# A change to a kernel

A Trainium2 kernel in raw Bass. Each change is traced through the code before it is run; then its result is given, and at the end why.

## The inputs

From the reference program:

~~~python
D_MODEL = 1024
BATCH = 1
SEQ = 256
DEPTH = 2
N_META = 16
EPS = 1e-6
GATE_CLAMP = 1.0 - 1e-6
CONV_DIM = D_MODEL // 2
CONV_K = 31
MLA_HEADS = D_MODEL // 128
Q_RANK = D_MODEL // 4
KV_RANK = D_MODEL // 8
NOPE_DIM = 64
ROPE_DIM = 32
V_DIM = 64
QK_DIM = NOPE_DIM + ROPE_DIM
ROPE_BASE = 10000.0
Q_BLOCK = 128
HGRN_HEADS = D_MODEL // 256
HGRN_DK = 128
HGRN_DV = (D_MODEL // 2) // HGRN_HEADS
HGRN_CHUNK = 64
D_FF = 4 * D_MODEL
N_BRANCH = 3
SPLIT_SIZES = (
    2 * CONV_DIM,
    Q_RANK,
    KV_RANK,
    ROPE_DIM,
    HGRN_HEADS * HGRN_DK,
    HGRN_HEADS * HGRN_DK,
    HGRN_HEADS * HGRN_DV,
    HGRN_HEADS * HGRN_DV,
    N_BRANCH * D_MODEL,
)
SPLIT_POINTS = tuple(int(s) for s in np.cumsum(SPLIT_SIZES)[:-1])
N_IN = int(sum(SPLIT_SIZES))
DEEPNORM_ALPHA = (2.0 * DEPTH) ** 0.25
DEEPNORM_BETA = (8.0 * DEPTH) ** -0.25
LN_EPS = 1e-5
N_ATTN_HEADS = 8
REL_BUCKETS = 32
REL_MAX_DIST = 2048
A_HEADS = 8
A_HEAD_DIM = D_MODEL // 16
A_BLOCK = 128
def setup_inputs(seed=0):
    out = dict(first_inputs(seed))
    for name, value in second_inputs(seed + 1).items():
        if name != "x":
            out[name + "_2"] = value
    return out
def setup_inputs(seed=0):
    import zlib
    import numpy as np
    out = dict(_drawn_inputs(seed))
    spreads = {}
    factors = {'conv_ln_b': 4.386,
     'q_a_norm_g': 3.512,
     'q_norm_g': 3.492,
     'k_norm_g': 3.84,
     'rel_bias_2': 4.632,
     'ab_conv_2': 2.825,
     'ab_head_norm_2': 34.105,
     'c_gate_b_2': 8.0,
     'c_cmp_pos_2': 4.663,
     'moe_br_g_2': 7.07,
     'moe_br_e_2': 26.068}
    for name, (base, spread) in spreads.items():
        noise = np.random.default_rng([zlib.crc32(name.encode()), seed]).standard_normal(out[name].shape)
        drawn = base * np.exp(spread * noise) if base else spread * noise
        out[name] = jnp.asarray(drawn.astype(out[name].dtype))
    for name, factor in factors.items():
        out[name] = (out[name] * factor).astype(out[name].dtype)
    return out
~~~

## The kernel

This version passes the check below. Parts that the changes do not touch are left out, as marked.

~~~python
from contextlib import ExitStack
import numpy as np
import concourse.bass as bass
from concourse import mybir
F32 = mybir.dt.float32
F32R = mybir.dt.float32r
I32 = mybir.dt.int32
ALU = mybir.AluOpType
ACT = mybir.ActivationFunctionType
AX = mybir.AxisListType
D = 1024
KT = D // 128
# ... lines 13 to 32 left out
NEXP, EH = 16, D // 2
GROUP = NEXP // 4
EXPERT_CHUNKS = 12
GROUP_ROWS = GROUP * EXPERT_CHUNKS * 128
NEG = -1e30
A_SCALE, C_SCALE = 64 ** -0.5, 128 ** -0.5
CHUNK = 1024
RING = 4
ROUTED_RING = 6
SPLIT = 4
# ... lines 43 to 57 left out
def weight_stream(i):
# ... lines 59 to 61 left out
        at = np.cumsum([0, 1024, 256, 128, 32, 512, 512, 512, 512, 3072])
        conv, cq, ckv, rope, hq, hf, hi, hg, gate = (w[:, at[j] : at[j + 1]] for j in range(9))
# ... lines 64 to 82 left out
    part = lambda j: w[:, 512 * j : 512 * j + 512]
    out += [feature_chunks(part(0)), feature_chunks(part(1)), token_chunks(part(2))]
    out += [feature_chunks(part(3)), feature_chunks(part(4)), token_chunks(part(5)), feature_chunks(part(6))]
    out += [feature_chunks(i["ab_w_out_2"][0])]
    moe = lambda l: experts(i["moe_w_gate_2"][l], i["moe_w_up_2"][l], i["moe_w_down_2"][l])
    out += [moe(0)]
# ... lines 89 to 96 left out
    out += [padded(w2), feature_chunks(i["c_w_out_2"][0]), moe(1)]
# ... lines 98 to 104 left out
    at, out = 0, {}
# ... lines 106 to 116 left out
CONSTS, NCONST = layout([
    ("ident", 128), ("flip", 128), ("ones", 128), ("causal", 528), ("logcount", 256), ("tri", SB),
    ("cos", T), ("sin", T), ("bucket", 384), ("rank", 4), ("pick", 31), ("eps", 2)])
# ... lines 120 to 122 left out
        at, n = PARAMS[name]
# ... lines 124 to 149 left out
        at = PARAMS[f"rbias{l}"][0]
# ... lines 151 to 161 left out
def constants():
    out = np.zeros((128, NCONST), np.float32)
    def put(name, a, row=0):
        at, n = CONSTS[name]
# ... lines 166 to 184 left out
    put("pick", np.tile(np.eye(31)[15], (128, 1)))
    put("eps", np.tile([EPS, LN_EPS], (128, 1)))
    put("rank", np.tile([4.0, 3.0, 2.0, 1.0], (128, 1)))
    return out
class Lane:
    def __init__(self, eng, step):
        self.eng, self.step, self.count = eng, step, {}
    def __call__(self, ins, sem=None):
        sem = sem or self.step
        n = self.count[sem.name] = self.count.get(sem.name, 0) + 1
        ins.then_inc(sem, 1)
        self.eng.wait_ge(sem, n)
class Splits:
    def __init__(self):
# ... lines 199 to 204 stand in the diff
        if routed:
            m = len(self.routed) % ROUTED_RING
            slot = m if m >= RING else (len(self.slot) - len(self.routed) + m) % RING
            self.routed[n] = routed
        before = self.last.get(slot)
        self.slot.append(slot)
        self.before.append(before)
        self.turn.append(1 if before is None else self.turn[before] + 1)
        self.last[slot] = n
    def limit(self, mark):
        begun, n = self.marks[mark]
        count = min(begun - 1 + SPLIT, len(self.chunks))
        while count and self.chunks[count - 1] > n - 2 + RING and self.before[self.chunks[count - 1]] not in self.known:
            count -= 1
        return count
class Follower:
    def __init__(self, splits, split):
        self.splits, self.split, self.next, self.paused = splits, split, 0, False
        self.ceilings = [splits.first["moe", l, "gate", 0, 0] for l in range(2)] + [len(splits.chunks)]
    def __call__(self, mark):
        while not self.paused and self.next < min(self.splits.limit(mark), self.ceilings[0]):
            self.one()
    def one(self):
        self.split(self.next, self.splits.chunks[self.next])
        self.next += 1
    def to(self, n):
        while self.next < n:
            self.one()
class Banks:
# ... lines 234 to 254 left out
    def freed(self, key):
        return self.free[self.of[key][0]]
    def await_read(self, eng, key):
        b, n = self.of[key]
        eng.wait_ge(self.free[b], n + 1)
def build_program(nc, stream, params, consts, x_in, out, scratch):
    n_chunks = stream.shape[0] // 128
    with ExitStack() as ctx:
# ... lines 263 to 265 left out
        def sem(name):
            if name not in sems:
                sems[name] = ctx.enter_context(nc.semaphore(name))
            return sems[name]
        ring = sb("ring", RING, CHUNK)
        W_HI = sb("W_HI", SPLIT, CHUNK, dtype=F32R)
        W_LO = sb("W_LO", SPLIT, CHUNK, dtype=F32R)
# ... lines 273 to 283 left out
        size = 212000 // 4 - ((RING + 2 * SPLIT) * CHUNK + 5 * KT * T + 8 * TP + NPAR + NCONST + 16 * 256 + 2 * TP + 264 + 120 + 64)
# ... lines 285 to 292 left out
        with ExitStack() as parts:
# ... lines 294 to 298 left out
            for l in range(DEPTH):
                width = T - first_column(l)
                row = -(-width // 64) * 64
                with ExitStack() as phase:
                    for tile, name, n in ((F1_HI, "F1_HI", FH), (F1_LO, "F1_LO", FH), (FN_HI, "FN_HI", KT), (FN_LO, "FN_LO", KT)):
                        tile.append(sb(f"{name}{l}", n, row, dtype=F32R, stack=phase)[:, :, :width])
                    F1.append(sb(f"F1{l}", 4, width, stack=phase))
                    assert 2 * (KT + FH) * row + 4 * width <= size
            with ExitStack() as phase:
# ... lines 308 to 316 left out
                SLOTG = sb("SLOTG", 3 * GROUP, stack=phase)
# ... lines 318 to 381 left out
        VC = at_region(2, 128)
        CG = at_region(2, 24)
        BLK = [b.rearrange("p (i n) -> p i n", i=32) for b in (at_region(960), MIX[:, :, :].rearrange("p k t -> p (k t)")[:, :960])]
        CHID = BC
        def par(name, rows=128):
            at, n = PARAMS[name]
            return PAR[:rows, at : at + n]
        def cst(name, lo=0, n=None, rows=128):
            at, w = CONSTS[name]
            return CST[:rows, at + lo : at + lo + (w if n is None else n)]
        def ones(k, m):
            return cst("ones", 0, m, k)
        ident = lambda k: cst("ident", 0, k, k)
        HT = XT[:, :, N_META:T]
# ... lines 396 to 402 stand in the diff
            return ring[:, s, :] if s < RING else SQ[:, CHUNK * (s - RING) : CHUNK * (s - RING) + CHUNK]
        block = ctx.enter_context(nc.Block())
        SCHEDULE = schedule()
        @block.tensor
        def _(pe):
            state = {"n": 0, "held": None, "release": []}
            keys = {}
            def filled(done):
                splits.marks[keys.pop(done.name)] = (len(splits.chunks), state["n"])
            def mm(dst, w, x, start=True, stop=True, done=None):
                if isinstance(w, tuple):
                    mm(dst, w[0], x[0], start, False)
                    mm(dst, w[0], x[1], False, False)
                    mm(dst, w[1], x[0], False, stop, done)
                    return
                ins = nc.tensor.matmul(dst, w, x, start=start, stop=stop, skip_group_check=True)
                if done is not None:
                    ins.then_inc(done, 1)
                    filled(done)
                elif state["release"]:
                    ins.then_inc(state["release"].pop(0), 1)
            def turn(dst, src, k, done=None):
                ins = nc.tensor.transpose(dst, src, ident(k))
                if done is not None:
                    ins.then_inc(done, 1)
# ... lines 428 to 434 stand in the diff
                state["release"] += [state["held"]] if state["held"] is not None else []
                state["held"] = split_used if split else w_used
# ... lines 437 to 443 stand in the diff
            def take(*key, bank=None):
                dst = banks.take(pe, key, bank)
                keys[banks.filled(key).name] = key
                return dst, banks.filled(key)
            def project(key, x, n=T, chunks=1, ready=None):
                dst, done = take(*key)
                for c in range(chunks):
                    w = chunk(isinstance(x(0), tuple))
                    for k in range(KT):
                        last = c == chunks - 1 and k == KT - 1
                        if ready is not None:
                            ready(8 * c + k)
                        mm(dst[:, :n], columns(w, 128 * k, 128), x(8 * c + k), c + k == 0, last, done if last else None)
            def tokens(key, x, tiles):
                dsts = [take(*key, i) for i in range(len(tiles))]
                for c in range(4):
                    w = chunk(isinstance(x(0, 0, 128), tuple))
                    splits.marks[(*key, "chunks")] = (len(splits.chunks), state["n"])
                    for i, (lo, n) in enumerate(tiles):
                        for k in range(2):
                            last = c == 3 and k == 1
                            mm(dsts[i][0][:n, :], x(2 * c + k, lo, n), columns(w, 512 * k, 512),
                               c + k == 0, last, dsts[i][1] if last else None)
            def half_projects(key, x, n, parts=range(4), ready=None):
                for c in parts:
                    w = chunk(isinstance(x(0), tuple))
# ... lines 470 to 483 left out
            def start():
                dst, done = take("bucket_bias")
                mm(dst[:HEADS, :384], PAR[:BUCKETS, PARAMS["rel"][0] : PARAMS["rel"][0] + HEADS], cst("bucket", rows=BUCKETS), done=done)
# ... lines 487 to 492 left out
            def till(name, before):
                return lambda k: pe.wait_ge(sem(name), before + k + 1)
# ... lines 495 to 561 left out
            def row_sums(key, x, rows, heads, lo=0, hi=None):
# ... lines 563 to 565 left out
                for h in range(lo, heads if hi is None else hi):
                    mm(dst[:heads, :T], cst("pick", 15 - h, heads, rows), x(h), h == 0, h == heads - 1, done if h == heads - 1 else None)
            def spread(key, row, rows, heads, roots):
                dst, done = take(*key)
                mm(dst[:rows, :T], ident(heads)[:, row : row + 1].to_broadcast([heads, rows]), roots[:heads, :T], done=done)
# ... lines 571 to 582 left out
            def mla_q(l):
                pe.wait_ge(sem("latents"), 2 * l + 1)
                for g in range(2):
                    w = chunk()
# ... lines 587 to 590 left out
            def mla_kv(l):
                pe.wait_ge(sem("latents"), 2 * l + 2)
                w = chunk()
# ... lines 594 to 646 left out
            def ff2(l, half):
                at = first_column(l)
                for m in range(KT):
                    project(("ff2", l, half, m), lambda k: (F1_HI[l][:, k, :], F1_LO[l][:, k, :]), T - at, chunks=2,
# ... lines 651 to 681 left out
            def a_scores(h):
# ... lines 683 to 685 left out
                rows = slice(64 * (h % 2), 64 * (h % 2) + 64)
                for i in range(2):
                    dst, done = take("a", h, i)
                    mm(dst[:, : 128 * i + 128], AQ[rows, h // 2, 128 * i : 128 * i + 128], AK[rows, h // 2, : 128 * i + 128], done=done)
            def turn_probs(key, ready, count, p):
                pe.wait_ge(sem(ready), count)
# ... lines 692 to 727 left out
            def y_out(l):
                def ready(k):
                    if l:
                        banks.await_read(pe, ("c_pv", k))
                    elif k < 4:
# ... lines 733 to 740 left out
            def mean_part(r, k):
# ... lines 742 to 744 left out
                banks.await_read(pe, ("moe", r // 2, "total", k // 2) if r % 2 else ("y_out", r // 2, k))
# ... lines 746 to 752 left out
            def router_rows(l):
# ... lines 754 to 762 left out
                pe.wait_ge(sem("before"), l + 1)
# ... lines 764 to 768 left out
                    dst, done = take("router", l, i, bank=i)
                    turn(dst[:, :20], LOGITS[:, 128 * i : 128 * i + 128], 20, done)
            def token_rows(l, i):
                for h in range(2):
                    dst, done = take("x_tok", l, i, h, bank=4 + 2 * i + h)
                    for k in range(4):
                        pe.wait_ge(sem("ln_done"), KT * 2 * l + 4 * h + k + 1)
                        turn(dst[:, 128 * k : 128 * k + 128], HT[:, 4 * h + k, 128 * i : 128 * i + 128], 128, done if k == 3 else None)
            def order(l):
                pe.wait_ge(sem("group_chosen"), l + 1)
                dst, done = take("counts", l, bank=2)
                mm(dst[:, 0:8], ones(128, 128), MS[:, 32:40])
                mm(dst[:, 8:16], BEF[:, :], MS[:, 32:40], done=done)
                for i in range(2):
                    token_rows(l, i)
# ... lines 784 to 790 stand in the diff
                pe.wait_ge(sem("expert_gates"), 2 * l + 2)
                dst, done = take("gates_turned", l, bank=4)
                for i in range(2):
                    turn(dst[:4, 128 * i : 128 * i + 128], SM[:, 232 + 4 * i : 236 + 4 * i], 128, done if i else None)
            def gates_spread(l):
                banks.await_read(pe, ("gates_turned", l))
                for p in range(2):
                    dst, done = take("gate_rows", l, p, bank=6 + p)
                    for j in range(2):
                        mm(dst[:, 256 * j : 256 * j + 256], ident(4)[:, 2 * p + j : 2 * p + j + 1].to_broadcast([4, 128]), GATT[:4, :], done=done if j else None)
            def gather(l, k):
                if k == 0:
                    pe.wait_ge(sem("slots_chosen"), l + 1)
                    for i in range(2):
                        for h in range(2):
                            banks.await_read(pe, ("x_tok", l, i, h))
                for p, tile in enumerate((XK_HI, XK_LO)):
                    dst, done = take("gathered", l, p, k, bank=4 + (2 * k + p) % 4)
# ... lines 809 to 821 left out
            def wide(l, part, e, c):
                bank = {"gate": 0 if e < 2 else 4, "up": 6 if e else 2}[part]
                outs = [again("moe", l, part, e, q) if c else take("moe", l, part, e, q, bank=bank + q) for q in range(2)]
                w = expert_chunk(l, part, e, c)
                for k in range(2):
                    if (part, e) == ("gate", 0):
                        pe.wait_ge(sem("x_split"), KT * (2 * l + 2) + 2 * c + k + 1)
                    for j in range(4):
                        dst, done = outs[j // 2]
                        last = c == 3 and k == 1
                        mm(dst[:, 256 * (j % 2) : 256 * (j % 2) + 256], columns(w, 512 * k + 128 * j, 128), x_parts(2 * c + k),
                           c + k == 0 and j % 2 == 0, last, done if last and j % 2 else None)
            def total(l, q):
                return banks.tile(("moe", l, "total", q)), banks.filled(("moe", l, "total", q))
            def wide_down(l, e, c):
                if e + c == 0:
                    for q in range(4):
                        take("moe", l, "total", q, bank=4 + q)
                w = expert_chunk(l, "down", e, c)
                pe.wait_ge(sem("hidden"), 2 * (GROUP * l + e) + c // 2 + 1)
                hi, lo = hidden_parts[e]
                for m in range(KT):
                    mm(total(l, m // 2)[0][:, 256 * (m % 2) : 256 * (m % 2) + 256], columns(w, 128 * m, 128), (hi[:, c, :], lo[:, c, :]),
                       e + c == 0 and m % 2 == 0, False)
            def rows(l, part, e, c):
                s = e // GROUP - 1
                key = ("moe", l, part, e)
                dst, done = again(*key) if c else take(*key, bank=(0, 2)[part == "up"])
                w = expert_chunk(l, part, e, c)
                for k in range(2):
                    at = slice(128 * s, 128 * s + 128)
                    last = c == 3 and k == 1
                    mm(dst[:, :], (XG_HI[:, 2 * c + k, at], XG_LO[:, 2 * c + k, at]), columns(w, 512 * k, 512), c + k == 0, last, done if last else None)
            def rows_turn(l, e):
                banks.await_read(pe, ("moe", l, "up", e))
                dst, done = take("moe", l, "turned", e, bank=2)
                for c in range(4):
                    turn(dst[:, 128 * c : 128 * c + 128], HS[:, 128 * c : 128 * c + 128], 128, done if c == 3 else None)
            def rows_down(l, e, c):
                s, first = e // GROUP - 1, e % GROUP + c == 0
                outs = [take("moe", l, "rows", s, h, bank=1 + 2 * h) if first else again("moe", l, "rows", s, h) for h in range(2)]
                w = expert_chunk(l, "down", e, c)
                if c == 0:
                    banks.await_read(pe, ("moe", l, "turned", e))
                for h, (dst, done) in enumerate(outs):
                    last = e % GROUP == GROUP - 1 and c == 3
                    mm(dst[:, :], (HS_HI[:, c, :], HS_LO[:, c, :]), columns(w, 512 * h, 512), first, last, done if last else None)
            def scatter(l, s):
                for m in range(KT):
                    if m % 4 == 0:
                        banks.await_read(pe, ("moe", l, "rows", s, m // 4))
# ... lines 873 to 876 left out
            def moe_lead(l):
                splits.marks["moe", l, "start"] = (len(splits.chunks), state["n"])
                for c in range(4):
                    wide(l, "gate", 0, c)
                for c in range(4):
                    wide(l, "up", 0, c)
# ... lines 883 to 888 left out
                for c in range(4):
                    wide(l, "gate", 1, c)
# ... lines 891 to 905 left out
            def compress(s):
                pe.wait_ge(sem("blocks"), s + 1)
                dst, done = take("c_hidden", s)
                for c in range(8):
                    w = chunk()
# ... lines 911 to 913 left out
            def compress2():
                w = chunk()
# ... lines 916 to 971 left out
            steps = locals()
            for name, *args in SCHEDULE:
                if name in steps:
                    steps[name](*args)
                splits.marks["step", name, *args] = (len(splits.chunks), state["n"])
            splits.known = frozenset(splits.chunks)
# ... lines 978 to 985 left out
        def _(act):
            lane = Lane(act, sem("scalar_step"))
            def split(s, n):
                act.wait_ge(arrived[splits.slot[n]], 16 * splits.turn[n])
                if s >= SPLIT:
                    act.wait_ge(split_used, s - SPLIT + 1)
                lane(nc.scalar.activation(W_HI[:, s % SPLIT, :], ring_slot(n), ACT.Copy), split_hi)
            follow = Follower(splits, split)
            def fn(dst, src, f, sem_=None, **kw):
                lane(nc.scalar.activation(dst, src, f, **kw), sem_)
            def fn_free(dst, src, f, key, **kw):
                nc.scalar.activation(dst, src, f, **kw).then_inc(banks.freed(key), 1)
                banks.await_read(act, key)
                follow(key)
            def wait_bank(*key):
                return banks.await_(act, key)
            def evacuate(key, dst, n=T, f=ACT.Copy, rows=128, **kw):
                fn_free(dst, wait_bank(*key)[:rows, :n], f, key, **kw)
            def root(key, dst, n, count, rows=128, eps=0):
                evacuate(key, dst, n, ACT.Sqrt, rows, scale=1.0 / count, bias=cst("eps", eps, 1, rows))
# ... lines 1006 to 1018 left out
            def norm(r):
                if r == 0:
                    act.wait_ge(sem("x_loaded"), 16)
                for k in range(KT):
                    if r % 2:
                        banks.await_read(act, ("mix_out", r // 2, k))
                    elif r:
# ... lines 1026 to 1043 left out
            def hgrn_rows(l):
                for i, (_, n) in enumerate(TOK1):
                    evacuate(("hi_rows", l, i), HV[:n, i, :], 512, rows=n)
# ... lines 1047 to 1055 left out
            def gate(l, b, m):
                if b == 2:
                    banks.await_read(act, ("branch", l, 0, m))
                elif l:
# ... lines 1060 to 1096 left out
            def mla_q(l):
                for h in range(HEADS):
                    evacuate(("q", l, h), QH[:QK, h, :], rows=QK)
            def mla_kv(l):
                for h in range(HEADS):
                    evacuate(("k", l, h), KH[:NOPE, h, :], rows=NOPE)
                for i, (_, n) in enumerate(TOK1):
                    evacuate(("v", l, i), MV[:n, i, :], 512, rows=n)
# ... lines 1105 to 1140 left out
            def ff2(l, half):
                for m in range(KT):
                    wait_bank("ff2", l, half, m)
                    follow(("ff2", l, half, m))
# ... lines 1145 to 1158 left out
            def y_chunks():
                follow.paused = False
                follow.to(splits.marks["step", "y_out", 0][0] - (KT - 1) + 2)
# ... lines 1162 to 1180 left out
            def turned(key, dst, before):
                src = wait_bank(*key)
                if before is not None:
                    wait_bank(*before)
# ... lines 1185 to 1189 left out
            def b_scores(h):
                if h == 0:
                    follow.paused = True
# ... lines 1193 to 1229 left out
            def abreast(l, *step):
                follow.to(min(splits.marks["step", step[0], l, *step[1:]][0] + SPLIT - 1, splits.first["moe", l, "last"] + 1))
            def moe_lead(l):
                first = lambda part, e, c=0: splits.first["moe", l, part, e, c]
                ahead = SPLIT - 1
                follow.to(first("gate", 0) + 2)
                x_tok_high(l, 0)
                follow.to(first("gate", 0) + 3)
                x_tok_high(l, 1)
                follow.to(first("gate", 0) + 5)
# ... lines 1240 to 1245 left out
                follow.to(first("up", 0) + ahead)
                for q in range(2):
                    evacuate(("moe", l, "gate", 0, q), SGM[:, 2 * q : 2 * q + 2, :], 512, ACT.Silu)
                for k in range(KT):
                    follow.to(first("up" if k < 4 else "gate", k // 4, k % 4) + 1 + ahead)
# ... lines 1251 to 1255 left out
                    evacuate(("gathered", l, 0, k), XG_HI[:, k, :], 384)
                    if k == 1:
                        evacuate(("gates_turned", l), GATT[:4, :], 256, rows=4)
# ... lines 1259 to 1262 left out
            def gate_out(l, e):
                for q in range(2):
                    act.wait_ge(sem("hidden"), 2 * (GROUP * l + e - 1) + q + 1)
                    evacuate(("moe", l, "gate", e, q), SGM[:, 2 * q : 2 * q + 2, :], 512, ACT.Silu)
            def wide(l, part, e, c):
                if (part, c) == ("gate", 3):
                    abreast(l, "wide", part, e, c)
                    gate_out(l, e)
            def rows(l, part, e, c):
                if (part, c) == ("gate", 3):
                    abreast(l, "rows", part, e, c)
                    evacuate(("moe", l, "gate", e), SGB[:, :], 512, ACT.Silu)
            def rows_turn(l, e):
                abreast(l, "rows_turn", e)
                fn(HS_HI[:, :, :], wait_bank("moe", l, "turned", e)[:, :].rearrange("p (c n) -> p c n", c=4), ACT.Copy, sem("rows_hi"))
            def rows_down(l, e, c):
                if (e % GROUP, c) == (GROUP - 1, 3):
                    abreast(l, "rows_down", e, c)
                    s = e // GROUP - 1
                    for h in range(2):
                        src = wait_bank("moe", l, "rows", s, h)[:, :].rearrange("p (c n) -> p c n", c=4)
                        fn(slot_rows(XG_HI, s)[:, 4 * h : 4 * h + 4, :], src, ACT.Copy, sem("rows_out_hi"))
            def moe_done(l):
                follow.to(splits.first["moe", l, "last"] + 1)
                follow.ceilings.pop(0)
            def c_in():
# ... lines 1289 to 1294 left out
                follow(("c_v", "chunks"))
# ... lines 1296 to 1306 left out
            def compress2():
                for s in range(2):
                    src = wait_bank("c_hidden_turned", s)[:, :64].rearrange("p (j n) -> p j n", j=2)[:, :, :30]
                    fn_free(CHID[:, 2 * s + 1, :64].rearrange("p (j n) -> p j n", j=2)[:, :, :30], src, ACT.Copy, ("c_hidden_turned", s))
                    for g in range(1 + s):
                        if s == 0:
                            evacuate(("c_cmp", s, g), KC[:, :], 30)
                        else:
                            evacuate(("c_cmp", s, g), VC[:15, g, :], 128, rows=15)
            def c_scores(h):
                for part, pieces in enumerate((((0, 1), (0, 2)), ((1, 1), (1, 2)), ((0, 0), (1, 0)))):
                    c_exps(h, 6 + 3 * (h - 3) + part + 1, pieces)
# ... lines 1319 to 1333 left out
            def c_turn_windows(h):
                before = ("c_pv", h - 2) if h >= 2 else None
                for b in range(2):
                    turned(("c_turned", h, b), PT[2 * (h % 2) + b], before)
            def c_turn_compressed(h):
                evacuate(("c_turned", h, 2), PCT[h % 2][:15, :], 256, rows=15)
            def c_values(h):
                fn(X_HI[:, h, :], wait_bank("c_pv", h)[:, :256], ACT.Copy, sem("c_high"))
                follow(("c_pv", h))
            steps = locals()
            for name, *args in SCHEDULE:
                follow.paused = name in ("blocks", "compress", "compress2", "c_windows", "c_compressed", "c_norm_windows", "c_turn_windows")
                if name in steps:
                    steps[name](*args)
                follow(("step", name, *args))
        @block.vector
# ... lines 1350 to 1355 stand in the diff
            def tt(dst, a, b, op, done=None):
                lane(nc.vector.tensor_tensor(dst, a, b, op), done)
            def ts(dst, a, s1, s2, op0, op1=None, done=None):
                ins = nc.vector.tensor_scalar(dst, a, s1, s2, op0) if op1 is None else nc.vector.tensor_scalar(dst, a, s1, s2, op0, op1)
                lane(ins, done)
            def stt(dst, a, s, b, op0, op1, done=None):
                lane(nc.vector.scalar_tensor_tensor(dst, a, s, b, op0, op1), done)
            def ttr(dst, a, b, op0, op1, init, acc, done=None):
                lane(nc.vector.tensor_tensor_reduce(dst, a, b, 1.0, init, op0, op1, acc), done)
            def wait_bank(*key):
                return banks.await_(dve, key)
            def free(ins, *key):
                ins.then_inc(banks.freed(key), 1)
                banks.await_read(dve, key)
                follow(key)
            def split_tile(hi, lo, x, done):
                lane(nc.vector.tensor_copy(hi, x))
                tt(lo, x, hi.bitcast(F32), ALU.subtract, done)
            def mean(key, dst, n, count):
                src = wait_bank(*key)
                free(nc.vector.tensor_scalar(dst, src[:, :n], 1.0 / count, None, ALU.mult), *key)
# ... lines 1377 to 1383 left out
            def start():
# ... lines 1385 to 1391 left out
                tt(ST[:, 8:12], l0, ST[:, 16:20], ALU.subtract)
                tt(ST[:, 12:16], l1, ST[:, 16:20], ALU.subtract, sem("lower_bound_args"))
# ... lines 1394 to 1399 left out
                tt(ST[:, 20:24], ST[:, 8:12], ST[:, 8:12], ALU.subtract)
                tt(ST[:, 24:28], ST[:, 12:16], ST[:, 8:12], ALU.subtract)
# ... lines 1402 to 1408 left out
            def bias():
                for g in range(4):
                    src = wait_bank("bias", g)[:, :].rearrange("p (h c) -> p h c", h=2)
                    mask = bc(cst("causal", 128, 256)[:, None, :], [128, 2, 256])
                    count = bc(cst("logcount")[:, None, :], [128, 2, 256])
                    tt(BIAS_C[:, 2 * g : 2 * g + 2, :], src, mask, ALU.add)
                    free(nc.vector.tensor_tensor(BIAS_A[:, 2 * g : 2 * g + 2, :], src, count, ALU.add), "bias", g)
# ... lines 1416 to 1442 left out
            def conv_norm(l):
                mean(("conv_mean", l), MU[:, :T], T, 512)
                tt(CO[:, :, :], CO[:, :, :], bc(MU[:, None, :T], [128, 4, T]), ALU.subtract, sem("conv_centered"))
# ... lines 1446 to 1461 left out
            def hgrn_prep(l):
# ... lines 1463 to 1477 left out
                tt(k4, bc(s4[:, :, 0:1], [128, 4 * TP // SS, SS]), s4, ALU.subtract, sem("strip_args"))
# ... lines 1479 to 1582 left out
            def ff1(l, half):
                for m in range(FH * half, FH * half + FH):
                    follow(("ff1", l, m))
# ... lines 1586 to 1593 left out
            def b_gates():
# ... lines 1595 to 1599 left out
                stt(ROWS[:4, 6, :], ROWS[:4, 3, :], 0.0, ROWS[:4, 5, :], ALU.min, ALU.subtract)
                lane(nc.vector.tensor_tensor_scan(ROWS[:4, 7, :], bc(cst("ones", 0, 1, 4), [4, 256]), ROWS[:4, 6, :], 0.0, ALU.mult, ALU.add))
                tt(ROWS[:4, 0, :], ROWS[:4, 4, :], ROWS[:4, 7, :], ALU.subtract)
# ... lines 1603 to 1622 left out
            def masked_max(key, p, src, bias_, acc, first=None):
                if first is not None:
                    wait_bank(*first)
# ... lines 1626 to 1643 left out
            def b_scores(h):
                if h == 0:
                    follow.paused = True
# ... lines 1647 to 1667 left out
            def y_chunks():
                follow.paused = False
                follow.to(splits.marks["step", "y_out", 0][0] - (KT - 1) + 2)
            def b_mean(g):
# ... lines 1672 to 1674 left out
                tt(y, y, AQ[:, pair, :], ALU.subtract, sem("b_centered"))
# ... lines 1676 to 1691 left out
            def c_split(h):
                dve.wait_ge(sem("c_high"), h + 1)
                src = wait_bank("c_pv", h)
                free(nc.vector.tensor_tensor(X_LO[:, h, :], src[:, :256], X_HI[:, h, :].bitcast(F32), ALU.subtract), "c_pv", h)
# ... lines 1696 to 1699 left out
            def layer_norm(r):
                mean(("ln_mean", r), MU[:, :256], 256, D)
                for k in range(KT):
                    tt(HT[:, k, :], HT[:, k, :], MU[:, :256], ALU.subtract, sem("ln_centered"))
# ... lines 1704 to 1708 left out
                ts(BEF[:, :], cst("causal", 256, 128), 0.0, None, ALU.is_lt, done=sem("before"))
                ts(MS[:, 20:24], cst("rank"), -float(GROUP_ROWS), 4.0 * GROUP_ROWS, ALU.mult, ALU.add)
# ... lines 1711 to 1722 left out
            def first_of(dst, x, top, scratch_, done=None):
                s4 = [128, 2, 4]
                tt(scratch_, x, bc(top, s4), ALU.is_equal)
                tt(scratch_, scratch_, bc(cst("rank")[:, None, :], s4), ALU.mult)
# ... lines 1727 to 1739 left out
            def order(l):
                src = wait_bank("counts", l)
                free(nc.vector.tensor_copy(MS[:, 48:64], src[:, 0:16]), "counts", l)
# ... lines 1743 to 1746 left out
                tt(MS[:, 8:12], MS[:, 8:12], cst("rank"), ALU.mult)
# ... lines 1748 to 1750 left out
                tt(MS[:, 28:32], MS[:, 20:24], MS[:, 24:28], ALU.subtract)
# ... lines 1752 to 1758 left out
                tt(slot, bc(own[:, :, 0:1], [128, 4, 4]), own, ALU.subtract)
# ... lines 1760 to 1769 left out
            def x_low(l, tiles):
                for k in tiles:
                    dve.wait_ge(sem("x_hi"), KT * l + k + 1)
                    tt(X_LO[:, k, :], HT[:, k, :], X_HI[:, k, :].bitcast(F32), ALU.subtract, sem("x_split"))
            def x_tok_low(l, i):
                for h in range(2):
# ... lines 1776 to 1778 left out
                    free(nc.vector.tensor_tensor(XK_LO[:, i, at], src[:, :], XK_HI[:, i, at].bitcast(F32), ALU.subtract), "x_tok", l, i, h)
            def expert_weights(l):
# ... lines 1781 to 1792 left out
                tt(RT[:, 46:48], RT[:, 52:54], RT[:, 50:52], ALU.subtract, sem("top_gap"))
# ... lines 1794 to 1804 left out
            def wide_hidden(l, e, q):
                at = slice(2 * q, 2 * q + 2)
                hi, lo = hidden_parts[e]
                src = wait_bank("moe", l, "up", e, q)[:, :].rearrange("p (j n) -> p j n", j=2)
                banks.await_read(dve, ("moe", l, "gate", e, q))
                free(nc.vector.tensor_tensor(HE[:, at, :], src, SGM[:, at, :], ALU.mult), "moe", l, "up", e, q)
                tt(HE[:, at, :], HE[:, at, :], bc(GB[:, e : e + 1, :], [128, 2, 256]), ALU.mult)
                split_tile(hi[:, at, :], lo[:, at, :], HE[:, at, :], sem("hidden"))
            def rows(l, part, e, c):
                if (part, c) == ("up", 3):
                    abreast(l, "rows", part, e, c)
                    src = wait_bank("moe", l, "up", e)
                    banks.await_read(dve, ("moe", l, "gate", e))
                    g = e - GROUP
                    free(nc.vector.scalar_tensor_tensor(HS[:, :], src[:, :], SLOTG[:, g : g + 1], SGB[:, :], ALU.mult, ALU.mult), "moe", l, "up", e)
            def rows_turn(l, e):
                abreast(l, "rows_turn", e)
                dve.wait_ge(sem("rows_hi"), (NEXP - GROUP) * l + e - GROUP + 1)
                src = wait_bank("moe", l, "turned", e)[:, :].rearrange("p (c n) -> p c n", c=4)
                free(nc.vector.tensor_tensor(HS_LO[:, :, :], src, HS_HI[:, :, :].bitcast(F32), ALU.subtract), "moe", l, "turned", e)
            def rows_down(l, e, c):
                if (e % GROUP, c) == (GROUP - 1, 3):
                    abreast(l, "rows_down", e, c)
                    s = e // GROUP - 1
                    for h in range(2):
                        dve.wait_ge(sem("rows_out_hi"), 6 * l + 2 * s + h + 1)
                        src = wait_bank("moe", l, "rows", s, h)[:, :].rearrange("p (c n) -> p c n", c=4)
                        hi, lo = (slot_rows(tile, s)[:, 4 * h : 4 * h + 4, :] for tile in (XG_HI, XG_LO))
                        free(nc.vector.tensor_tensor(lo, src, hi.bitcast(F32), ALU.subtract), "moe", l, "rows", s, h)
# ... lines 1834 to 1840 left out
            def abreast(l, *step):
                follow.to(min(splits.marks["step", step[0], l, *step[1:]][0] + SPLIT - 1, splits.first["moe", l, "last"] + 1))
            def moe_lead(l):
                first = lambda part, e, c=0: splits.first["moe", l, part, e, c]
                ahead = SPLIT - 1
                x_low(l, range(2))
                follow.to(first("gate", 0) + 1)
                x_low(l, range(2, 4))
                follow.to(first("gate", 0) + 2)
                x_low(l, range(4, KT))
                follow.to(first("gate", 0) + 3)
                x_tok_low(l, 0)
                follow.to(first("gate", 0) + 4)
                x_tok_low(l, 1)
                follow.to(first("gate", 0) + 5)
                expert_weights(l)
                for k in range(KT):
                    if k == 4:
                        follow.to(first("gate", 1) + ahead)
                        banks.await_read(dve, ("gate_rows", l, 1))
                        wide_hidden(l, 0, 0)
                        follow.to(first("gate", 1) + 1 + ahead)
                        wide_hidden(l, 0, 1)
                    follow.to(first("up" if k < 4 else "gate", k // 4, k % 4) + 1 + ahead)
                    src = wait_bank("gathered", l, 1, k)
                    free(nc.vector.tensor_copy(XG_LO[:, k, :], src[:, :384]), "gathered", l, 1, k)
            def hidden(l, e, q):
                abreast(l, "hidden", e, q)
                wide_hidden(l, e, q)
            def moe_done(l):
                follow.to(splits.first["moe", l, "last"] + 1)
                for q in range(4):
                    src = wait_bank("moe", l, "total", q)[:, :].rearrange("p (k n) -> p k n", k=2)
                    x = HT[:, 2 * q : 2 * q + 2, :]
                    ins = nc.vector.scalar_tensor_tensor(x, x, ALPHA, src, ALU.mult, ALU.add)
                    free(ins, "moe", l, "total", q)
                follow.ceilings.pop(0)
# ... lines 1878 to 1946 left out
                if 1 in branches:
                    for i in range(2):
                        n = 128 * i + 128
                        p = PAIRS[h % 3][:, :, i, :n]
                        tt(p, p, bc(SM[:, s + 2 + i : s + 6 : 2][:, :, None], [128, 2, n]), ALU.mult, sem("c_probs") if i else None)
                if 0 in branches:
                    p = PC[h % 3][:, :, :15]
                    tt(p, p, bc(SM[:, s : s + 2, None], [128, 2, 15]), ALU.mult, sem("c_probs"))
            steps = locals()
            for name, *args in SCHEDULE:
                follow.paused = name in ("blocks", "compress", "compress2", "c_windows", "c_compressed", "c_norm_windows", "c_turn_windows")
                if name in steps:
                    steps[name](*args)
                follow(("step", name, *args))
# ... lines 1961 to 1966 stand in the diff
                    for k in range(KT):
                        w = par(f"router{l}")[:, 20 * k : 20 * k + 20]
                        lane(nc.gpsimd.tensor_scalar(w, w, par(f"lng0_{l}")[:, k : k + 1], None, ALU.mult), sem("router_scaled") if k == 7 else None)
            def conv_taps(l):
                banks.await_read(pool, ("conv_a", l, 3))
                product = HKK[:, 0, :T]
                for i in range(CONV_K):
                    x, w, b = tap(l, 3, i)
                    if i == 0:
                        lane(nc.gpsimd.tensor_scalar(CO[:, 3, :], x, w, b, ALU.mult, ALU.add))
                    else:
                        lane(nc.gpsimd.tensor_scalar(product, x, w, None, ALU.mult))
                        lane(nc.gpsimd.tensor_tensor(CO[:, 3, :], product, CO[:, 3, :], ALU.add), sem("conv_out3") if i == CONV_K - 1 else None)
            def hgrn_args(l, i):
# ... lines 1981 to 1985 left out
                shape = [128, 8, 4, SB]
                b = HB[:, :, lo : lo + SB]
                ref = b.rearrange("p h (j f) -> p j h f", f=SS)[:, :, :, 0:1]
                lane(nc.gpsimd.tensor_tensor(qq, bc(b[:, None, :, :], shape), bc(ref, shape), ALU.subtract), None if i else sem("decay_args"))
                if i:
                    kk = d[:, 1024 : 1024 + 4 * lo].rearrange("p (h s) -> p h s", h=4)
                    lane(nc.gpsimd.tensor_tensor(kk, bc(HB[:, :, lo : lo + 1], [128, 4, lo]), HB[:, :, :lo], ALU.subtract), sem("decay_args"))
            def ff1(l, half):
                for m in range(FH * half, FH * half + FH):
                    banks.await_read(pool, ("ff1", l, m))
                    x = F1[l][:, m % 4, :]
                    lane(nc.gpsimd.tensor_tensor(x, x, x, ALU.mult), sem("squared"))
            def ab_in():
                banks.await_(pool, ("aq", 0))
# ... lines 2000 to 2007 stand in the diff
            sp.dma_start(CST[:, :], consts).then_inc(sem("loaded"), 16)
# ... lines 2009 to 2024 stand in the diff
                l, g, c = splits.routed[n]
                if l not in begin:
                    begin[l] = 128 * n
                    sp.wait_ge(sem("order"), l + 1)
                if (l, g) not in group_at:
                    group_at[l, g] = sp.value_load(ORD[0:1, g : g + 1], min_val=0, max_val=3 * GROUP_ROWS)
                load(n, group_at[l, g] + (begin[l] + 128 * c))
            for k in range(KT):
                sp.wait_ge(sem("ln_done"), KT * 3 + k + 1)
                sp.dma_start(out[:, k, :], HT[:, k, :]).then_inc(sem("stored"), 16)
            sp.wait_ge(sem("stored"), 16 * KT)
def experts_order(l):
    row = lambda part, e: [("rows_down" if part == "down" else "rows", l, *(() if part == "down" else (part,)), e, c) for c in range(4)]
    wide = lambda part, e: [("wide", l, part, e, c) for c in range(4)]
    down = lambda e: [("wide_down", l, e, c) for c in range(4)]
    hidden = lambda e: [("hidden", l, e, q) for q in range(2)]
    s = [("moe_lead", l)] + row("gate", GROUP) + row("up", GROUP) + wide("up", 1) + [("rows_turn", l, GROUP)]
    pending = hidden(1)
    for e in range(GROUP + 1, NEXP):
        s += row("gate", e)
        if e < 3 * GROUP:
            n = e - GROUP - 1
            between = (wide("gate", 2) + wide("up", 2) + wide("gate", 3) + wide("up", 3))[(16 * n) // 6 : (16 * n + 16) // 6]
        else:
            n = 4 * (e - 3 * GROUP)
# ... lines 2050 to 2052 left out
        s += [("rows_turn", l, e)]
        pending = [h for u in (2, 3) if ("wide", l, "up", u, 3) in between for h in hidden(u)]
        if e > 3 * GROUP and e < 3 * GROUP + 3:
            s += [("scatter", l, e - 3 * GROUP - 1)]
    return s + down(3)[2:3] + row("down", NEXP - 1) + down(3)[3:] + [("scatter", l, 2), ("moe_done", l)]
# ... lines 2058 to 2132 left out
~~~

## The check

Each version is built for the chip and then run in the instruction-level simulator with its race detector on. The run must end, and the outputs must be finite and agree with the reference within bounds. A version can fail by a data race, a semaphore race, a deadlock, NaN or inf, wrong values, a read of memory that it has not written, or a refusal by the build. The simulator fills memory that was never written with NaN and refuses most reads of bytes that still belong to an earlier tile. The race detector takes semaphore waits and drains, with what follows from them, as order. Queue order serves between TensorE's matmuls and transposes, except in the row-tile case below; on another engine it does not order a compute instruction's write after an earlier compute instruction's read, whatever the distance. It also counts as data races, when nothing orders them, two engines on one PSUM bank and 32-partition quadrant, reads included; two matmuls from different row tiles of one tiling mode into one bank and quadrant; and two Pool instructions in which different Q7 cores both read or both write the same 16 partitions, the cores being counted from each operand's start partition. A wait on an engine's compute instruction covers its earlier compute instructions. Most reads of SBUF or PSUM bytes last written under another tensor's name are refused, padding included.

## Change 1, to the kernel above

~~~diff
--- before.py
+++ after.py
@@ -199,6 +199,7 @@
         self.chunks, self.marks, self.known = [], {}, ()
         self.first, self.routed = {}, {}
         self.slot, self.turn, self.before, self.last = [], [], [], {}
+        self.by_pool = []
     def place(self, routed):
         n = len(self.slot)
         slot = n % RING
@@ -396,7 +397,7 @@
         LOGITS = SQ[:20, 2048:2304]
         banks = Banks(psum, [sem(f"bank_full{b}") for b in range(8)], [sem(f"bank_free{b}") for b in range(8)])
         arrived = [sem(f"weights_arrived{s}") for s in range(ROUTED_RING)]
-        w_used, split_hi, split_lo, split_used = (sem(n) for n in ("weights_used", "split_hi", "split_lo", "split_used"))
+        w_used, split_hi, split_lo, split_pool, split_used = (sem(n) for n in ("weights_used", "split_hi", "split_lo", "split_pool", "split_used"))
         splits = Splits()
         def ring_slot(n):
             s = splits.slot[n]
@@ -428,7 +429,7 @@
                     filled(done)
             def columns(w, lo, n):
                 return tuple(p[:, lo : lo + n] for p in w) if isinstance(w, tuple) else w[:, lo : lo + n]
-            def chunk(split=False, routed=None):
+            def chunk(split=False, routed=None, by_pool=False):
                 n = state["n"]
                 splits.place(routed)
                 state["n"] += 1
@@ -437,7 +438,8 @@
                 if split:
                     i = len(splits.chunks)
                     splits.chunks.append(n)
-                    pe.wait_ge(split_lo, i + 1)
+                    splits.by_pool.append(by_pool)
+                    pe.wait_ge(split_pool if by_pool else split_lo, splits.by_pool.count(by_pool))
                     return W_HI[:, i % SPLIT, :], W_LO[:, i % SPLIT, :]
                 pe.wait_ge(arrived[splits.slot[n]], 16 * splits.turn[n])
                 return ring_slot(n)
@@ -784,7 +786,7 @@
             def expert_chunk(l, part, e, c):
                 splits.first["moe", l, part, e, c] = splits.first["moe", l, "last"] = len(splits.chunks)
                 at = EXPERT_CHUNKS * (e % GROUP) + 4 * ("gate", "up", "down").index(part)
-                return chunk(True, (l, e // GROUP, at + c))
+                return chunk(True, (l, e // GROUP, at + c), by_pool=(at + c) % 4 == 3)
             def again(*key):
                 return banks.tile(key), banks.filled(key)
             def gates_turn(l):
@@ -1350,6 +1352,8 @@
         def _(dve):
             lane = Lane(dve, sem("vector_step"))
             def split(s, n):
+                if splits.by_pool[s]:
+                    return
                 dve.wait_ge(split_hi, s + 1)
                 lane(nc.vector.tensor_tensor(W_LO[:, s % SPLIT, :], ring_slot(n), W_HI[:, s % SPLIT, :].bitcast(F32), ALU.subtract), split_lo)
             follow = Follower(splits, split)
@@ -1961,6 +1965,17 @@
         @block.gpsimd
         def _(pool):
             lane = Lane(pool, sem("gpsimd_step"))
+            def split(s, n):
+                if not splits.by_pool[s]:
+                    return
+                pool.wait_ge(split_hi, s + 1)
+                lane(nc.gpsimd.tensor_tensor(W_LO[:, s % SPLIT, :], ring_slot(n), W_HI[:, s % SPLIT, :].bitcast(F32), ALU.subtract), split_pool)
+            follow = Follower(splits, split)
+            def abreast(l, step):
+                follow.to(min(splits.marks[step][0] + SPLIT - 1, splits.first["moe", l, "last"] + 1))
+            def moe_done(l):
+                follow.to(splits.first["moe", l, "last"] + 1)
+                follow.ceilings.pop(0)
             def start():
                 for l in range(DEPTH):
                     banks.await_(pool, ("router_offset", l))
@@ -2000,8 +2015,11 @@
                 lane(nc.gpsimd.memset(BIN[:, :, 0:3], 0.0), sem("b_padding"))
             steps = locals()
             for name, *args in SCHEDULE:
-                if name in steps:
+                if name in ("moe_lead", "wide", "rows", "rows_turn", "rows_down", "wide_down"):
+                    abreast(args[0], ("step", name, *args))
+                elif name in steps:
                     steps[name](*args)
+                follow(("step", name, *args))
         @block.sync
         def _(sp):
             sp.dma_start(XT[:, :, :], x_in).then_inc(sem("x_loaded"), 16)
@@ -2009,16 +2027,16 @@
             sp.dma_start(PAR[:, :], params).then_inc(sem("loaded"), 16)
             def load(n, row):
                 sp.dma_start(ring_slot(n), stream[bass.ds(row, 128), :]).then_inc(arrived[splits.slot[n]], 16)
-            split_chunks = set(splits.chunks)
-            rank, counts = [], [0, 0]
+            maker = {n: split_pool if by_pool else split_lo for n, by_pool in zip(splits.chunks, splits.by_pool)}
+            rank, counts = [], {}
             for n in range(n_chunks):
-                counts[n in split_chunks] += 1
-                rank.append((n in split_chunks, counts[n in split_chunks]))
+                freed = maker.get(n, w_used)
+                counts[freed.name] = counts.get(freed.name, 0) + 1
+                rank.append((freed, counts[freed.name]))
             group_at, begin = {}, {}
             for n in range(n_chunks):
                 if splits.before[n] is not None:
-                    split_, count = rank[splits.before[n]]
-                    sp.wait_ge(split_lo if split_ else w_used, count)
+                    sp.wait_ge(*rank[splits.before[n]])
                 if n not in splits.routed:
                     load(n, 128 * n)
                     continue
~~~

### Trace

1. The diff in order.
 - `Splits` gains the list `by_pool`.
 - A semaphore `split_pool` is created.
 - `chunk` takes `by_pool`, appends it, and waits on `split_pool` or `split_lo` at a count per maker.
 - `expert_chunk` passes `by_pool=(at + c) % 4 == 3`.
 - The vector `split` returns early for those chunks.
 - The gpsimd block gains `split`, `follow`, `abreast` and `moe_done`, and its schedule loop calls them. The new instruction reads `ring_slot(n)` and `W_HI[:, s % 4]` and writes `W_LO[:, s % 4]`.
 - The sync block picks the semaphore that frees a ring slot through `maker` and `rank`.

2. Which chunks move. `at = EXPERT_CHUNKS * (e % GROUP) + 4 * index` is 12·(0..3) + 0, 4 or 8, always a multiple of 4, so `by_pool` is true exactly for c = 3. Every other `chunk(...)` call printed leaves the default False. `splits.chunks.append(n)` and `splits.by_pool.append(by_pool)` stand side by side, so index s means the same chunk in both lists. The tensor block is built first, so both are complete before the other engines read them.

3. Do the PE counts match the increments? After the append, `splits.by_pool.count(by_pool)` is the chunk's rank among those of its maker. Take a first expert chunk with index B, all B earlier ones being vector's. Chunks B, B+1, B+2 wait for `split_lo` ≥ B+1, B+2, B+3. Chunk B+3 waits for `split_pool` ≥ 1. Chunk B+4 waits for `split_lo` ≥ B+4. Vector increments `split_lo` once per chunk it makes, in order of s, so its increment for B+4 is number B+4. Pool's for B+3 is its first. Near the end the same ranking holds: a last c = 3 chunk takes rank equal to the number of such chunks. Each semaphore has one incrementing engine, and `Lane` waits its own count after each instruction. No count can be met by a different increment.

4. Is the Pool's read of `ring_slot(n)` and `W_HI` ordered after the writes? `pool.wait_ge(split_hi, s + 1)` comes first. ACT increments `split_hi` for every s, including Pool's chunks, and before that waited `arrived[...]` for the DMA. So the bytes of both operands are written before the read, by a chain of waits.

5. Is the write of `W_LO[:, s % 4]` ordered after the earlier readers? For s = B+3 the slot's former user is chunk B−1. ACT waits `split_used` ≥ s−3 = B before making W_HI for s, and the B-th increment follows chunk B−1's matmuls. Pool inherits this through `split_hi`. The former writer of the slot, vector or Pool, was waited for by PE before those matmuls. The other direction: vector writing the slot for s+4 waits `split_hi` ≥ s+5, behind ACT's wait for `split_used` ≥ s+1, behind PE's wait on `split_pool` for s. The write-after-write across the two engines is ordered.

6. Does ACT overwrite `W_HI[:, s % 4]` while Pool still reads it? ACT for s+4 needs `split_used` ≥ s+1. PE gives that only after chunk s's matmuls, which waited on `split_pool`, incremented when the Pool instruction completes. Closed by that chain.

7. Ring reuse. `maker` maps chunk n to its semaphore, `w_used` by default; `counts` is kept per semaphore name and runs in order of n, which is the order in which the chunks were appended. So the rank equals the count of step 3. `sp.wait_ge(*rank[splits.before[n]])` for a slot last held by a Pool chunk waits until Pool has read it; ACT's read of the same slot came before, since Pool waited `split_hi`. The slot's next DMA increments `arrived` only after ACT's wait for the earlier turn, so that semaphore stays unambiguous too.

8. Slots 4 and 5 lie in `SQ`. Could a later writer of `SQ` catch the Pool's last read? PE's last expert matmuls wait on `split_pool` for their chunk; the final `scatter` into the totals is later on PE, and vector's `moe_done` waits on those totals. Work after that point inherits the Pool's reads. The omitted writers of `SQ` cannot be checked line by line.

9. Deadlock. Pool's ceilings start at `first["moe", 0, "gate", 0, 0]`, so calls of `follow(("step", ...))` before the experts pass over chunks that belong to vector and emit nothing. In the expert steps `abreast` looks up `splits.marks["step", name, *args]`, a key that the tensor loop writes for every step. `min(..., last + 1)` bounds it and `moe_done` goes to `last + 1` and pops the ceiling. Between the two expert sections no chunk is Pool's.
 Does Pool wait on anything that depends on its own later work? Inside the experts its printed work is only splits, each waiting on `split_hi` s+1 in chunk order. ACT for s waits for PE on s−4, whose Pool part, if any, is earlier in Pool's order. DMA for a slot waits for an earlier chunk. All edges point to lower chunk numbers, so no cycle arises. Running three chunks ahead with `SPLIT - 1` delays nobody, because Pool has no other duty there.

10. Vector loses its wait on `split_hi` for c = 3. Do its neighbours need that wait? `x_low` waits `x_hi`, `wide_hidden` waits banks, `rows_turn` waits `rows_hi`, `rows_down` waits `rows_out_hi`; each has its own. They do not lean on the dropped one.

11. Legality on Pool. All operands are SBUF, 128 partitions from partition 0, 1024 contiguous 4-byte elements. The Trainium skill's GPSIMD page forbids PSUM and lists `tensor_tensor` as an ordinary operation, each core on its own 16 partitions; none of the three operands is PSUM. The output is float32r, the dtype that the matmul needs and that vector wrote. Whether Pool may write float32r the Trainium skill does not say; no printed Pool line is seen to do so. The same subtraction rounds to the same stored type, so values should hold. Because every operand starts at partition 0, successive Pool instructions use the same cores for the same partitions, and `Lane` waits between them.

12. Names. `steps = locals()` on Pool now also holds `split`, `follow`, `abreast` and `moe_done`; among printed schedule names only `moe_done` matches, as intended. `wide`, `rows` and the others go to the first branch.

13. Weighing: counts, slot reuse and progress all close. The riskiest new access is Pool's write of `W_LO[:, s % SPLIT, :]`, closed by `pool.wait_ge(split_hi, s + 1)` behind ACT's wait on `split_used`. The remaining doubt is float32r output on Pool. The forecast is a pass.

Verdict before the run: it passes the check (chance of passing: 87 in 100).

### Result

The version failed with a data race.

~~~text
RaceCondition: Single-core race (core 0)
READ(XG_LO) without proper synchronization with prior op WRITE(XG_LO) which is DVE instruction #1455, but this READ is only synchronized with DVE instructions through #1454.
Prior Instruction I-21973 : DVE TensorCopy wait:S[bank_full7]>=77 out=[dt.float32r@XG_LO_set+2688:[[3072, 128], [1, 384]]] in=[dt.float32@psum_set+3584:[[4096, 128], [1, 384]]]  update:S[bank_free7]++1
Current Instruction I-7921 :  PE Matmult out=[dt.float32@psum_set:[[4096, 128], [1, 512]]] in=[dt.float32r@W_HI_set+3584:[[4096, 128], [1, 512]], dt.float32r@XG_LO_set+2688:[[3072, 128], [1, 128]]] start_tensor_calc=False stop_tensor_calc=True tile_size=(128, 128) tile_position=(0, 0)  update:S[bank_full0]++1
~~~

## Trying a fix

PE reads `XG_LO` before it has waited for vector instruction #1455, a write at 2688 = 7·384, so tile 7, from bank 7. That is the last copy of `moe_lead`. The reader takes `W_HI` at 3584 = 3·1024 + 512: `rows`, c = 3, k = 1, expert `GROUP`. Before that copy, `follow.to(first("gate", 1, 3) + 1 + ahead)` lets vector split through that expert's c = 2. Its c = 3 split used to follow the copy, so PE's `split_lo` wait covered both. With `by_pool=(at + c) % 4 == 3`, PE waits on `split_pool`, which carries ACT's work through `split_hi` but not vector's. PE needs its own wait for tile 7's bank release. The c = 2 wait covers tile 6; `wide`, `wide_down`, `rows_down` and `scatter` have printed waits of their own.

~~~diff
--- before.py
+++ after.py
@@ -850,4 +850,6 @@
                 key = ("moe", l, part, e)
                 dst, done = again(*key) if c else take(*key, bank=(0, 2)[part == "up"])
+                if (part, e, c) == ("gate", GROUP, 3):
+                    banks.await_read(pe, ("gathered", l, 1, KT - 1))
                 w = expert_chunk(l, part, e, c)
                 for k in range(2):
~~~

The release of ("gathered", l, 1, 7) is attached to the vector copy itself, so PE's wait covers tile 7 and all earlier tiles, in both layers. Bank 7 is next taken by `wide("up", 1)`, later on PE, so no later increment can meet the count. Vector needs only splits through c = 2 before the copy, and those need `split_used` from chunks four back, so no cycle forms. What remains is another implicit order in left-out lines, or float32r output on Pool. Chance of passing: 85 in 100.

The patched version passed the check.

The passing run confirms that PE's missing order on tile 7 was the fault, and no second one showed in the simulator; the patched version was not run on a chip. The patch cures the fault with a real wait and keeps every c = 3 expert split on Pool. The wait stands before c = 3's `k == 0` matmuls, which need only tile 6; the old `split_lo` wait for c = 3 stood there too. The printed code shows no other place to mend.

## Why change 1 failed

The deciding rule comes from the check: a wait on an engine's compute instruction covers that engine's earlier compute instructions, together with what that engine had itself waited for. Pool had waited for ACT's work through `split_hi`, but nothing had ordered it after vector's copy. Before the change, that carried the copy to PE inside the wait for the next vector split. A chip could be harmed: the Trainium skill's architecture page says that engines synchronize only through semaphores and that unsynced access to the same memory is a real hazard.

The trace in hindsight. The forecast was wrong, and so was step 13, which left float32r output on Pool as the only remaining doubt. Step 10's question was too narrow. It asked whether vector's own later instructions leaned on its dropped `split_hi` wait, not what PE had drawn from the `split_lo` wait that the diff replaced with `split_pool if by_pool else split_lo`. Step 3 checked only that the new counts match, and step 4 only Pool's operands. No step visited `XG_LO`.

The printed `rows` takes `w = expert_chunk(l, part, e, c)` and then reads `XG_LO[:, 2 * c + k, at]` with no wait of its own. Vector's `moe_lead` prints the `follow.to(...)` before each copy. Counting there shows the splits for c = 0, 1, 2 made after copies k = 4, 5, 6, which covers the reads of tiles 0 to 5 and leaves only c = 3 in need of copy 7. Where PE's gathers stand among these chunks is left out, but the `follow(key)` in `free` does not run ahead of these calls: it stops at `self.ceilings[0]`, which vector's `moe_lead` has already passed.

`XG_HI` stays ordered, since Pool waits `split_hi` and ACT makes it for c = 3 after its own k = 7 evacuation. Step 11's doubt about float32r on Pool is answered for the simulator: the patched version passed with that write.

To carry over. When a wait moves from one engine's semaphore to another's, list every buffer that the waiting engine reads or writes afterwards, and check which accesses to it were ordered only through the old wait, because the old engine had issued them, or had waited for them, before the awaited instruction. Each needs another chain of waits.
